# A change to a kernel

A Trainium2 kernel in raw Bass for eight cores. Each change is traced through the code before it is run; then its result is given, and at the end why.

## The inputs

From the reference program:

~~~python
D_MODEL = 1024
BATCH = 8
SEQ = 2048
DEPTH = 4
N_MIXERS = 3
N_A_LAYERS = (DEPTH + 2) // 3
N_B_LAYERS = (DEPTH + 1) // 3
N_C_LAYERS = DEPTH // 3
A_CHUNK = 128
A_GROUPS = 8
A_WIDTH = 3 * D_MODEL
A_GROUP_DIM = A_WIDTH // A_GROUPS
B_WIDTH = D_MODEL
B_WINDOWS = (2, 4, 8, 16)
B_GROUPS = len(B_WINDOWS)
B_GROUP_DIM = B_WIDTH // B_GROUPS
C_WIDTH = D_MODEL
C_KERNEL = 31
MLP_HIDDEN = 4 * D_MODEL
EPS = 1e-6
kernel_name = "interleaved_gmlp_pool_conformer_trunk"
def setup_inputs(seed: int = 0) -> dict:
    key = jax.random.key(seed)
    ks = iter(jax.random.split(key, 32))
    def nrm(shape, scale):
        return jax.random.normal(next(ks), shape, jnp.float32) * scale
    def gain(shape, noise=0.05):
        return 1.0 + nrm(shape, noise)
    na, nb, nc = N_A_LAYERS, N_B_LAYERS, N_C_LAYERS
    return {
        "x": nrm((BATCH, SEQ, D_MODEL), 1.0),
        "norm_mix": gain((DEPTH, D_MODEL)),
        "norm_mlp": gain((DEPTH, D_MODEL)),
        "norm_final": gain((D_MODEL,)),
        "a_w_in": nrm((na, D_MODEL, 2 * A_WIDTH), D_MODEL ** -0.5),
        "a_b_in": nrm((na, 2 * A_WIDTH), 0.01),
        "a_vn_g": gain((na, A_WIDTH)),
        "a_vn_b": nrm((na, A_WIDTH), 0.01),
        "a_w_s": nrm((na, A_GROUPS, A_CHUNK, A_CHUNK), A_CHUNK ** -0.5),
        "a_b_s": gain((na, A_GROUPS, A_CHUNK), 0.1),
        "a_w_out": nrm((na, A_WIDTH, D_MODEL), A_WIDTH ** -0.5),
        "b_w_in": nrm((nb, D_MODEL, B_WIDTH), D_MODEL ** -0.5),
        "b_w_grp": nrm((nb, B_GROUPS, B_GROUP_DIM, B_GROUP_DIM), B_GROUP_DIM ** -0.5),
        "b_b_grp": nrm((nb, B_GROUPS, B_GROUP_DIM), 0.01),
        "b_scale": gain((nb, B_WIDTH), 0.1),
        "b_w_out": nrm((nb, B_WIDTH, D_MODEL), B_WIDTH ** -0.5),
        "c_w_in": nrm((nc, D_MODEL, 2 * C_WIDTH), D_MODEL ** -0.5),
        "c_w_dw": nrm((nc, C_KERNEL, C_WIDTH), C_KERNEL ** -0.5),
        "c_b_dw": nrm((nc, C_WIDTH), 0.01),
        "c_ln_g": gain((nc, C_WIDTH)),
        "c_ln_b": nrm((nc, C_WIDTH), 0.01),
        "c_w_out": nrm((nc, C_WIDTH, D_MODEL), C_WIDTH ** -0.5),
        "m_w1": nrm((DEPTH, D_MODEL, MLP_HIDDEN), D_MODEL ** -0.5),
        "m_w2": nrm((DEPTH, MLP_HIDDEN, D_MODEL), MLP_HIDDEN ** -0.5),
    }
~~~

## The kernel

This version passes the check below. Parts that the changes do not touch are left out, as marked.

~~~python
import numpy as np
from contextlib import ExitStack
import concourse.bass as bass
import concourse.mybir as mybir
from concourse.bass_utils import run_bass_kernel_spmd
F32 = mybir.dt.float32
BF16 = mybir.dt.bfloat16
AF = mybir.ActivationFunctionType
ALU = mybir.AluOpType
D = 1024
KC = 8
AW = 3072
# ... lines 13 to 17 left out
NSLOT = 5
NSQ = 8
SLOT_ELEMS = 4096
# ... lines 21 to 23 left out
    def add(name, ncols):
        nonlocal n
        cols[name] = n
        n += ncols
# ... lines 28 to 41 left out
PCOLS, NPCOL = _pvec_layout()
# ... lines 43 to 45 left out
def build_pvec(inp):
    pv = np.zeros((128, NPCOL), dtype=np.float32)
# ... lines 48 to 58 left out
    put("b_bgrp", np.asarray(inp["b_b_grp"][0]).reshape(-1))
    put("b_scale", inp["b_scale"][0])
    put("c_bdw", inp["c_b_dw"][0])
    put("c_lng", inp["c_ln_g"][0])
    put("c_lnb", inp["c_ln_b"][0])
# ... lines 64 to 78 stand in the diff
    w = w.reshape(*lead, k // 128, 128, f // 512, 512)
# ... lines 80 to 86 stand in the diff
    return {n: np.ascontiguousarray(w) for n, w in out.items()}
class Marks:
    def __init__(self, sems):
# ... lines 90 to 96 left out
    def up(self, sem, *keys, by=1):
        n = self.count.get(sem, 0) + by
        self.count[sem] = n
        for key in keys:
            if self.silent and key in self.at:
                raise ValueError(f"marked twice: {key}")
            self.at[key] = (sem, n)
        return self.sems[sem], by
# ... lines 105 to 112 left out
    def wait_ge(self, key):
        if key is None or self.marks.silent:
            return
        sem, n = self.marks.at[key]
        if self.seen.get(sem, 0) < n:
            self.seen[sem] = n
            self.e.wait_ge(self.marks.sems[sem], n)
class Ring:
    def __init__(self, n):
        self.n = n
        self.of = {}
        self.restart()
    def restart(self):
        self.order = list(range(self.n))
        self.held = [None] * self.n
    def take(self, use, among=None):
        slot = next(s for s in self.order if among is None or s in among)
        self.order.remove(slot)
        self.order.append(slot)
        old, self.held[slot] = self.held[slot], use
        self.of[use] = slot
        return slot, old
NT = 4
S = 512 * NT
PHASES = ("a0", "m0", "b1", "m1", "c2", "m2", "a3", "m3")
def xv(l, mlp=False):
    return 2 * l + (2 if mlp else 1)
def build_program():
    nc = bass.Bass("TRN2", target_bir_lowering=False)
    es = ExitStack()
    dram = {}
    def din(name, shape):
        dram[name] = nc.dram_tensor(name, list(shape), F32, kind="ExternalInput").ap()
    din("x", (D, S))
    din("pvec", (128, NPCOL))
    din("a_w_in", (2, 12, 128, 4096))
    din("a_b_in", (2, 2 * AW))
    din("a_w_s", (2, 8, 128, 128))
    din("a_b_s", (2, 8 * 128))
    din("a_w_out", (2, 4, 2, 128, 3072))
# ... lines 153 to 161 stand in the diff
    def sb(name, shape, dt, stack=es):
        return stack.enter_context(nc.sbuf_tensor(name, list(shape), dt))
    sem_names = ["x_in%d" % i for i in range(10)] + ["pv_in", "consts", "invc", "banks", "stat_mm", "squares", "sq_sum", "comb", "cst", "wgs", "wg_in", "log", "inv_root",
                 "inv", "h", "mh", "relu", "hidden", "x_sum", "brow", "v_bias", "masked", "wmb", "gain_bias", "gelu_v", "v_stat",
                 "aggr", "v_root", "v_inv", "v_norm", "gelu_u", "gate", "gated", "bsp", "halo", "p", "sums", "pooled", "grp",
                 "sig", "glu", "yT", "clear", "spread", "spread_p", "toep0", "toep1", "conv", "conv2", "acc", "mean", "var", "cinv", "cent", "z", "scaled"]
    sem_names += ["w_in%d" % i for i in range(NSLOT)]
    sem_names += ["%s%d" % (n, i) for i in range(2) for n in ("ws_in", "bs_in")]
    sem_names += ["out%d" % i for i in range(16)]
    sems = {n: es.enter_context(nc.semaphore(n)) for n in sem_names}
    mark = Marks(sems)
    up = mark.up
    xT = sb("xT", (128, KC, S), F32)
    pv = sb("pv", (128, NPCOL), F32)
    ident = sb("ident", (128, 128), F32)
# ... lines 177 to 179 left out
    onesm = sb("onesm", (128, 128), BF16)
    epst = sb("epst", (128, 1), F32)
    ring = [sb(f"ring{i}", (128, SLOT_ELEMS), BF16) for i in range(NSLOT)]
    sqs = sb("rsq", (128, NSQ, 512), BF16)
    sqb = [sqs[:, i, :] for i in range(NSQ)]
    sdb = [sb(f"rsd{i}", (128, 512), F32) for i in range(2)]
    hTp = [sb(f"hTp{i}", (128, KC, 512), BF16) for i in range(2)]
    banks = [es.enter_context(nc.psum_tensor(f"bank{i}", [128, 512], F32)) for i in range(8)]
# ... lines 188 to 206 left out
    with ExitStack() as ph:
        b_pext = [sb(f"b_pext{i}", (128, KC, 528), F32, ph) for i in range(2)]
        b_tA = sb("b_tA", (128, KC, 528), F32, ph)
        b_tB = sb("b_tB", (128, 6, 528), F32, ph)
        b_pooled = sb("b_pooled", (128, KC, 512), BF16, ph)
        b_bsp = sb("b_bsp", (128, 8), BF16, ph)
# ... lines 213 to 230 stand in the diff
        return r.of.get(use, 0) if mark.silent else r.of[use]
    def bank(use):
        return banks[slot(bank_ring, use)]
    def w_slot(use, a):
        s = ring[slot(w_ring, use)]
        return s[:].rearrange("p (a b) -> p a b", a=a)
    def pooled(tt):
        return w_slot(("pool2",), 8) if tt == 2 else b_pooled
    def before(l, mlp):
        if mlp:
            return ("x", 7, 3, xv(l))
        return ("x", 7, 3, xv(l - 1, True)) if l else None
    held_sq = {}
# ... lines 244 to 254 left out
    def pe_take(pe, use, among=None):
        i, old = bank_ring.take(use, among)
        if old is not None:
            pe.wait_ge(("drained", old))
        return banks[i]
    def pe_stat(pe, k, parts=(0,)):
        bk = pe_take(pe, ("stat", k))
        for n, i in enumerate(parts):
            pe.wait_ge(("sum", k))
            if i == 7:
                pe.wait_ge(("sq", k, 7))
            mm = pe.e.matmul(bk[:], lhsT=onesm[:], rhs=sqb[i], start=(n == 0), stop=(n == len(parts) - 1))
        mm.then_inc(*up("stat_mm", ("stat", k)))
# ... lines 268 to 375 left out
        for tt in range(NT):
# ... lines 377 to 388 left out
    def pe_mixer_b(pe, l):
# ... lines 390 to 401 left out
        def comb():
            bc = pe_take(pe, ("bc",))
            rest = [i for i in range(8) if i != bank_ring.of[("bc",)]]
            for h in range(2):
# ... lines 406 to 415 left out
                for dc in range(4 * h, 4 * h + 4):
                    for kc in range(KC):
                        mm = pe.e.matmul(bc[:, dc:dc + 1], lhsT=w[:, kc, dc % 4 * 128:(dc % 4 + 1) * 128], rhs=b_bsp[:, kc:kc + 1], start=(kc == 0), stop=(kc == 7))
                keys = [("w_used", ("bo", h))] + ([("bc",)] if h else [])
                mm.then_inc(*up("banks", *keys))
        def o_part(tt):
            src = pooled(tt)
            for dc in range(KC):
                bk = pe_take(pe, ("bo", tt, dc))
# ... lines 425 to 427 left out
                for kc in range(KC):
                    mm = pe.e.matmul(bk[:], lhsT=w[:, kc, dc % 4 * 128:(dc % 4 + 1) * 128], rhs=src[:, kc, :], start=(kc == 0), stop=(kc == 7))
                keys = [("bo", tt, dc)] + ([("w_used", ("Wc", dc // 4))] if tt == 3 and dc % 4 == 3 else [])
                if (tt, dc) == (2, 7):
                    keys.append(("w_used", ("pool2",)))
                mm.then_inc(*up("banks", *keys))
# ... lines 434 to 438 left out
        p_part(2)
        o_part(0)
        p_part(3)
# ... lines 442 to 518 stand in the diff
        for l in range(4):
            (pe_mixer_a, pe_mixer_b, pe_mixer_c)[l % 3](pe, l)
            pe_mlp(pe, l)
    def act_squares(act, k, tt, v, wide=True):
        act.wait_ge(held_sq.get("k"))
        held_sq["k"] = ("stat", k)
        if wide:
            for h in range(2):
                for kc in range(4 * h, 4 * h + 4):
                    act.wait_ge(("x", kc, tt, v))
                act.e.activation(out=sqs[:, 4 * h:4 * h + 4, :], in_=xT[:, 4 * h:4 * h + 4, tt * 512:(tt + 1) * 512], func=AF.Square).then_inc(
                    *up("squares", ("sq", k, 4 * h + 3)))
            return
        for kc in range(KC):
            act.wait_ge(("x", kc, tt, v))
            act.e.activation(out=sqb[kc], in_=xs(kc, tt), func=AF.Square).then_inc(*up("squares", ("sq", k, kc)))
# ... lines 535 to 541 left out
    def act_norm_inv(act, k, also=None):
        i, old = sd_ring.take(k)
        act.wait_ge(also)
        act_inv(act, k, sdb[i][:], ("sd_used", old) if old is not None else None)
    def mlp_inv(l, t):
        return (sdb[slot(sd_ring, ("m", l, t))] if t < 2 else m_inv[t - 2])[:]
    def act_mlp_inv(act, l, t):
        if t < 2:
            act_norm_inv(act, ("m", l, t))
        else:
            act_inv(act, ("m", l, t), m_inv[t - 2][:], before(l, True))
# ... lines 553 to 555 left out
        for kc in range(KC):
# ... lines 557 to 619 left out
        for tt in range(NT):
# ... lines 621 to 638 left out
    def act_mixer_b(act, l):
# ... lines 640 to 651 left out
        def comb():
            for h in range(2):
                w = w_slot(("Wc", h), 8)
                act.wait_ge(wc_old[h])
                for i in range(8):
                    act.wait_ge(("wc", h, i))
                    act.e.activation(out=w[:, i, :], in_=bank(("wc", h, i))[:], func=AF.Copy, scale=0.5 if i < 2 else 1.0).then_inc(*up("comb", ("wcs", h, i), ("drained", ("wc", h, i))))
            act.wait_ge(("bc",))
            act.e.activation(out=b_cst[:], in_=bank(("bc",))[:, 0:8], func=AF.Copy).then_inc(*up("cst", ("cst",), ("drained", ("bc",))))
# ... lines 661 to 666 left out
        for t in range(2):
            act_squares(act, ("m", l, t), t, xv(l))
            act_mlp_gain(act, l, t, ("p", t + 2, 7))
# ... lines 670 to 740 stand in the diff
        for l in range(4):
            (act_mixer_a, act_mixer_b, act_mixer_c)[l % 3](act, l)
            act_mlp(act, l)
    def dve_sum(dve, k):
        dve.wait_ge(("sq", k, 3))
        dve.wait_ge(("sq", k, 7))
        dve.e.tensor_tensor(out=sqs[:, 0:4, :], in0=sqs[:, 0:4, :], in1=sqs[:, 4:8, :], op=ALU.add).then_inc(*up("sq_sum", ("sum4", k)))
        dve.wait_ge(("sum4", k))
        dve.e.tensor_tensor(out=sqs[:, 0:2, :], in0=sqs[:, 0:2, :], in1=sqs[:, 2:4, :], op=ALU.add).then_inc(*up("sq_sum", ("sum2", k)))
        dve.wait_ge(("sum2", k))
        dve.e.tensor_tensor(out=sqs[:, 0, :], in0=sqs[:, 0, :], in1=sqs[:, 1, :], op=ALU.add).then_inc(*up("sq_sum", ("sum", k)))
    def dve_norm(dve, k, hk, gain, tt, v, dst, free):
        sd = sdb[slot(sd_ring, k)]
        g = PCOLS[gain]
        dve.wait_ge(("inv", k))
        dve.wait_ge(("pv",))
        dve.wait_ge(free)
        for kc in range(KC):
            dve.wait_ge(("x", kc, tt, v))
# ... lines 760 to 767 stand in the diff
        dve.e.tensor_tensor(out=xs(dc, tt), in0=bank(use)[:], in1=xs(dc, tt), op=ALU.add).then_inc(
            *up("x_sum", ("x", dc, tt, v), ("drained", use)))
    def dve_final(dve, tt, chunks):
        k = ("f", 3, tt)
        sd = sdb[slot(sd_ring, k)]
        g = PCOLS["norm_final"]
        dve.wait_ge(("inv", k))
        for kc in chunks:
            dve.wait_ge(("x", kc, tt, xv(3, True)))
            keys = [("y", kc, tt)] + ([("sd_used", k)] if kc == 7 else [])
            dve.e.scalar_tensor_tensor(out=xs(kc, tt), in0=xs(kc, tt), scalar=pv[:, g + kc:g + kc + 1], in1=sd[:], op0=ALU.mult, op1=ALU.mult).then_inc(
                *up("scaled", *keys))
    def dve_mlp(dve, l):
        def w1(p, fb):
            for n, (t, fc) in enumerate(w1_order(p, fb)):
# ... lines 783 to 787 left out
                keys = [("sd_used", ("m", l, t))] if f == 31 else []
                dve.e.scalar_tensor_tensor(out=m_rl[n % 2][:], in0=bank(("w1", l, t, f))[:], scalar=0.0, in1=mlp_inv(l, t), op0=ALU.max, op1=ALU.mult).then_inc(
                    *up("relu", ("rl", l, t, f), ("drained", ("w1", l, t, f)), *keys))
        def add(t, dc):
            dve_add(dve, ("w2", l, t, dc), dc, t, xv(l, True))
        free = {}
# ... lines 794 to 848 left out
                        dve.e.scalar_tensor_tensor(out=a_S[:, cj, :], in0=bank(("rs", l, g // 4))[:, g % 4 * 128:(g % 4 + 1) * 128],
                                                   scalar=pv[:, vb + cj:vb + cj + 1], in1=a_bsb[:, g, :], op0=ALU.mult, op1=ALU.add).then_inc(
                            *up("gain_bias", *keys))
# ... lines 852 to 891 left out
        for tt in range(NT):
# ... lines 893 to 909 left out
    def dve_mixer_b(dve, l):
# ... lines 911 to 959 left out
        def add(tt, dc):
            use, v = ("bo", tt, dc), xv(l)
            dve.wait_ge(use)
            dve.wait_ge(("cst",))
            dve.wait_ge(("x", dc, tt, v - 1))
            dve.e.scalar_tensor_tensor(out=xs(dc, tt), in0=bank(use)[:], scalar=b_cst[:, dc:dc + 1], in1=xs(dc, tt), op0=ALU.add, op1=ALU.add).then_inc(
                *up("x_sum", ("x", dc, tt, v), ("drained", use)))
# ... lines 967 to 971 left out
        for kc in range(KC):
# ... lines 973 to 982 left out
        for dc in range(KC):
# ... lines 984 to 988 left out
        for dc in range(5):
# ... lines 990 to 992 left out
        for dc in range(5, KC):
            add(1, dc)
        dve_sum(dve, ("m", l, 0))
        for dc in range(KC):
            add(2, dc)
        dve_sum(dve, ("m", l, 1))
        for dc in range(KC):
# ... lines 1000 to 1086 stand in the diff
            (dve_mixer_a, dve_mixer_b, dve_mixer_c)[l % 3](dve, l)
            dve_mlp(dve, l)
    def load(pool, use, src, among=None):
        i, old = w_ring.take(use, among)
        if old is not None:
            pool.wait_ge(("w_used", old))
# ... lines 1093 to 1103 stand in the diff
                        load(pool, ("w2", l, t, dc), dram["m_w2"][l, dc])
            else:
                for dc in range(KC):
                    load(pool, ("w2", l, p, dc), dram["m_w2"][l, dc])
    def pool_mixer_a(pool, l):
        ia = l // 3
        w_in, w_out = dram["a_w_in"][ia], dram["a_w_out"][ia]
# ... lines 1111 to 1118 left out
        for tt in range(NT):
# ... lines 1120 to 1126 left out
    def pool_mixer_b(pool, l):
        for h in range(2):
            load(pool, ("bi", h), dram["b_w_in"][0, h])
        i, old = w_ring.take(("wgf",))
        pool.wait_ge(("w_used", old))
        pool.e.dma_start(out=ring[i][:].bitcast(F32), in_=dram["b_w_grp"][0], max_dma_last_dim=8192).then_inc(*up("w_in%d" % i, ("w", "wgf"), by=16))
        for h in range(2):
            load(pool, ("bo", h), dram["b_w_out"][0, h])
        _, old = w_ring.take(("Wc", 0), (i,))
        wc_old[0] = ("w_used", old)
        _, old = w_ring.take(("Wc", 1), (w_ring.of[("bo", 0)],))
        wc_old[1] = ("w_used", old)
# ... lines 1139 to 1176 stand in the diff
        pool.e.memset(onesm[:], 1.0 / D).then_inc(*up("consts"))
        pool.e.memset(epst[:], EPS).then_inc(*up("consts"))
        pool.wait_ge(("onesf",))
# ... lines 1180 to 1188 left out
    def sp_program(e):
# ... lines 1190 to 1205 left out
        sp.e.dma_start(out=pv[:], in_=dram["pvec"]).then_inc(*up("pv_in", ("pv",), by=16))
# ... lines 1207 to 1211 left out
        for tt in range(NT):
            for h in range(4):
                sp.wait_ge(("y", 2 * h + 1, tt))
                sp.e.dma_start(out=out_d[h * 256:(h + 1) * 256, tt * 512:(tt + 1) * 512].rearrange("(kc p) s -> p kc s", p=128),
                               in_=xT[:, 2 * h:2 * h + 2, tt * 512:(tt + 1) * 512]).then_inc(*up("out%d" % (tt * 4 + h), ("out", tt, h), by=16))
        for tt in range(NT):
            for h in range(4):
                sp.wait_ge(("out", tt, h))
# ... lines 1220 to 1225 stand in the diff
    for program in (pool_program, sp_program, act_program, pe_program, dve_program):
        program(Silent())
    restart(False)
# ... lines 1229 to 1250 left out
~~~

## The check

Each version is built for the chip and then run in the instruction-level simulator with its race detector on. The run must end, and the outputs must be finite and agree with the reference within bounds. A version can fail by a data race, a semaphore race, a deadlock, NaN or inf, wrong values, a read of memory that it has not written, or a refusal by the build. The simulator fills memory that was never written with NaN and refuses most reads of bytes that still belong to an earlier tile. The race detector takes semaphore waits and drains, with what follows from them, as order. Queue order serves between TensorE's matmuls and transposes, except in the row-tile case below; on another engine it does not order a compute instruction's write after an earlier compute instruction's read, whatever the distance. It also counts as data races, when nothing orders them, two engines on one PSUM bank and 32-partition quadrant, reads included; two matmuls from different row tiles of one tiling mode into one bank and quadrant; and two Pool instructions in which different Q7 cores both read or both write the same 16 partitions, the cores being counted from each operand's start partition. A wait on an engine's compute instruction covers its earlier compute instructions. Most reads of SBUF or PSUM bytes last written under another tensor's name are refused, padding included.

## Change 1, to the kernel above

~~~diff
--- before.py
+++ after.py
@@ -64,15 +64,15 @@
     return pv
 def build_toep(w_dw):
     w = np.asarray(w_dw, dtype=np.float32).reshape(CK, 8, 4, 32)
-    out = np.zeros((4, 32, 8, 2, 32, 32), dtype=np.float32)
+    out = np.zeros((4, 32, 8, 32, 2, 32), dtype=np.float32)
     for t in range(32):
         for to in range(32):
             k0, k1 = CK - 1 - to + t, t - to - 2
             if 0 <= k0 < CK:
-                out[:, t, :, 0, :, to] = w[k0].transpose(1, 0, 2)
+                out[:, t, :, :, 0, to] = w[k0].transpose(1, 0, 2)
             if 0 <= k1 < CK:
-                out[:, t, :, 1, :, to] = w[k1].transpose(1, 0, 2)
-    return np.ascontiguousarray(out.reshape(128, 8, 2 * 32 * 32))
+                out[:, t, :, :, 1, to] = w[k1].transpose(1, 0, 2)
+    return np.ascontiguousarray(out.reshape(128, 16, 1024))
 def rows(w):
     *lead, k, f = w.shape
     n = len(lead)
@@ -80,7 +80,8 @@
     return w.transpose(*range(n), n + 2, n + 1, n, n + 3).reshape(*lead, f // 512, 128, k * 4)
 def build_blocks(inp):
     f = {n: np.asarray(inp[n], dtype=np.float32) for n in DENSE}
-    out = {n: rows(f[n]) for n in ("a_w_in", "b_w_in", "b_w_out", "c_w_in", "c_w_out", "m_w1")}
+    out = {n: rows(f[n]) for n in ("a_w_in", "b_w_in", "b_w_out", "c_w_out", "m_w1")}
+    out["c_w_in"] = f["c_w_in"][0].reshape(8, 128, 2, 8, 128).transpose(3, 1, 2, 0, 4).reshape(8, 128, 2048)
     out["m_w2"] = f["m_w2"].reshape(4, 32, 128, 8, 128).transpose(0, 3, 2, 1, 4).reshape(4, 8, 128, 4096)
     out["a_w_out"] = f["a_w_out"].reshape(2, 2, 12, 128, 4, 256).transpose(0, 4, 1, 3, 2, 5).reshape(2, 4, 2, 128, 3072)
     out["b_w_grp"] = f["b_w_grp"].reshape(4, 256, 2, 128).transpose(3, 0, 2, 1).reshape(1, 128, 2048)
@@ -153,9 +154,9 @@
     din("b_w_in", (1, 2, 128, 4096))
     din("b_w_grp", (1, 128, 2048))
     din("b_w_out", (1, 2, 128, 4096))
-    din("c_w_in", (1, 4, 128, 4096))
+    din("c_w_in", (8, 128, 2048))
     din("c_w_out", (1, 2, 128, 4096))
-    din("toep", (128, 8, 2048))
+    din("toep", (128, 16, 1024))
     din("m_w1", (4, 8, 128, 4096))
     din("m_w2", (4, 8, 128, 4096))
     out_d = nc.dram_tensor("out", [D, S], F32, kind="ExternalOutput").ap()
@@ -213,18 +214,18 @@
         b_cst = sb("b_cst", (128, 8), F32, ph)
         b_fx = sb("b_fx", (128, 2, 16), F32, ph)
     with ExitStack() as ph:
-        c_reg = sb("c_reg", (128, 32768), BF16, ph)
+        c_h = sb("c_h", (128, 2, KC, 512), BF16, ph)
+        c_out4 = sb("c_out4", (128, 4, S), F32, ph)
+        c_yT = sb("c_yT", (128, 3, 64, 32), BF16, ph)
+        c_sg = [sb(f"c_sg{i}", (128, 512), F32, ph) for i in range(2)]
         c_y = sb("c_y", (128, 2, 512), BF16, ph)
-        c_sg = [sb(f"c_sg{i}", (128, 512), F32, ph) for i in range(2)]
-        c_rs1 = sb("c_rs1", (128, 512), F32, ph)
+        c_tp = sb("c_tp", (128, 2, 1024), BF16, ph)
     b_wgs = b_pooled[:].rearrange("p a b -> p (a b)")[:, 0:2048].rearrange("p (a b) -> p a b", a=8)
-    c_yT = [c_reg[:, 16384 + dc * 2048:16384 + (dc + 1) * 2048].rearrange("p (b c) -> p b c", c=32) for dc in range(KC)]
-    c_acc = [c_reg[:, dc * 4096:(dc + 1) * 4096].bitcast(F32) for dc in range(KC)]
-    c_rs = [c_y[:].rearrange("p a b -> p (a b)").bitcast(F32), c_rs1[:]]
-    c_mean = [sdb[0], sdb[1]]
-    c_nr = c_sg
-    c_cT = [h[:].rearrange("p a b -> p (a b)").bitcast(F32) for h in hTp]
-    bank_ring, w_ring, sq_ring, sd_ring = Ring(8), Ring(NSLOT), Ring(NSQ), Ring(2)
+    c_scr = c_yT[:].rearrange("p a b c -> p (a b c)").bitcast(F32)
+    c_mean, c_rs, c_nr = ([c_scr[:, (2 * n + i) * 512:(2 * n + i + 1) * 512] for i in range(2)] for n in range(3))
+    c_cT = sqs[:].rearrange("p a b -> p (a b)").bitcast(F32)
+    c_sq = [sdb[i // 2][:].bitcast(BF16)[:, i % 2 * 512:(i % 2 + 1) * 512] for i in range(4)]
+    bank_ring, w_ring, sq_ring, sd_ring = Ring(8), Ring(NSLOT), Ring(4), Ring(2)
     def xs(kc, tt):
         return xT[:, kc, tt * 512:(tt + 1) * 512]
     def slot(r, use):
@@ -442,77 +443,105 @@
         for tt in range(1, NT):
             o_part(tt)
     LOW, HIGH = (0, 1, 2, 3), (4, 5, 6, 7)
+    GLU_C = [(0, 0), (0, 1), (1, 0), (1, 1), (2, 0), (2, 1), (0, 2), (1, 2), (2, 2), (0, 3), (1, 3), (2, 3)]
+    GLU_C += [(dc, t) for dc in range(3, KC) for t in range(NT)]
+    CONV_C = {10 + 2 * dc + h: [(dc, 2 * h), (dc, 2 * h + 1)] for dc in range(3) for h in range(2)}
+    CONV_C.update({4 * dc + 4 + j: [(dc, j)] for dc in range(3, 7) for j in range(4)})
+    SUMS_C = {12 + 2 * dc + t: (t, dc) for dc in range(3) for t in range(2)}
+    SUMS_C.update({4 * dc + 8 + t: (t, dc) for dc in range(3, 6) for t in range(2)})
+    def c_hT(t):
+        return hTp[t] if t < 2 else c_h[:, t - 2]
+    def c_weight(dc):
+        s = ring[slot(w_ring, ("cwB",) if dc in (2, 3) else ("cwA",))]
+        return s[:, dc % 2 * 2048:(dc % 2 + 1) * 2048].rearrange("p (n k c) -> p n k c", n=2, k=8)
+    def c_toep(hc):
+        return w_slot(("T", hc % 2), 16).rearrange("p c (e o) -> p c e o", e=2)
+    def c_acc(dc):
+        if dc < 4:
+            return c_out4[:, dc, :]
+        if dc < 6:
+            return ring[slot(w_ring, ("cwB",) if dc == 4 else ("X",))][:].bitcast(F32)
+        return c_h[:, dc - 6].rearrange("p a b -> p (a b)").bitcast(F32)
     def pe_mixer_c(pe, l):
-        def glu(tt):
-            for dc in range(KC):
-                for n in ("ca", "cg"):
-                    bk = pe_take(pe, (n, tt, dc))
-                    pe.wait_ge(("w", n, dc // 4))
-                    pe.wait_ge(("h", l, tt, 7))
-                    w = w_slot((n, dc // 4), 8)
-                    for kc in range(KC):
-                        mm = pe.e.matmul(bk[:], lhsT=w[:, kc, dc % 4 * 128:(dc % 4 + 1) * 128], rhs=hTp[tt % 2][:, kc, :], start=(kc == 0), stop=(kc == 7))
-                    mm.then_inc(*up("banks", (n, tt, dc)))
-        def conv(dc):
-            y = c_yT[dc]
-            pe.wait_ge(("spread", dc, 1))
-            pe.wait_ge(("spread", dc, 3))
+        def glu(i):
+            dc, t = GLU_C[i]
+            w = c_weight(dc)
+            for n, name in ((1, "cg"), (0, "ca")):
+                bk = pe_take(pe, (name, i), None if i < 10 else LOW)
+                pe.wait_ge(("w", "cw", dc))
+                pe.wait_ge(("h", l, t, 7))
+                for kc in range(KC):
+                    mm = pe.e.matmul(bk[:], lhsT=w[:, n, kc, :], rhs=c_hT(t)[:, kc, :], start=(kc == 0), stop=(kc == 7))
+                keys = [(name, i)]
+                if name == "ca" and t == 3:
+                    keys += [("cw_used", dc)] + ([("w_used", ("cwA",))] if dc == 7 else [])
+                mm.then_inc(*up("banks", *keys))
+        def conv(dc, j):
+            y, w = c_yT[:, dc % 3], c_toep(2 * dc + j // 2)
+            bk = pe_take(pe, ("cv", dc, j), LOW)
+            pe.wait_ge(("spread", 2 * dc + j // 2))
             pe.wait_ge(("yT", 3, dc))
-            for j in range(4):
-                bk = pe_take(pe, ("cv", dc, j), LOW)
-                for c in range(8):
-                    w0, w1 = (w_slot((n, dc % 2), 32)[:, j * 8 + c, :] for n in ("ca", "cg"))
-                    pe.e.matmul(bk[:, c * 64:(c + 1) * 64], lhsT=w0, rhs=y[:, :, j * 8 + c], start=True, stop=False)
-                    mm = pe.e.matmul(bk[:, c * 64 + 1:(c + 1) * 64], lhsT=w1, rhs=y[:, 0:63, j * 8 + c], start=False, stop=True)
-                keys = [("w_used", (n, dc % 2)) for n in ("ca", "cg")] if j == 3 and dc > 5 else []
-                mm.then_inc(*up("banks", ("cv", dc, j), *keys))
-        def stat(bm, bq, tt, dc):
-            for bk, n in ((bm, "cm"), (bq, "cq")):
+            for c in range(8):
+                cc = j % 2 * 8 + c
+                pe.e.matmul(bk[:, c * 64:(c + 1) * 64], lhsT=w[:, cc, 0, :], rhs=y[:, :, j * 8 + c], start=True, stop=False)
+                mm = pe.e.matmul(bk[:, c * 64 + 1:(c + 1) * 64], lhsT=w[:, cc, 1, :], rhs=y[:, 0:63, j * 8 + c], start=False, stop=True)
+            keys = [("cv", dc, j)] + ([("w_used", ("T", j // 2))] if dc == 7 and j % 2 else [])
+            mm.then_inc(*up("banks", *keys))
+        def stat(tt, dc):
+            for n in ("cm", "cq"):
+                if dc == 0:
+                    pe_take(pe, (n, tt), HIGH if tt < 2 else LOW if tt == 2 else pair2)
+                    if tt == 2:
+                        pair2.append(bank_ring.of[(n, tt)])
                 pe.wait_ge(("sq", (n, tt), dc))
                 keys = [("sq_taken", (n, tt), dc)] + ([(n, tt)] if dc == 7 else [])
-                pe.e.matmul(bk[:], lhsT=onesm[:], rhs=sqb[slot(sq_ring, ((n, tt), dc))], start=(dc == 0), stop=(dc == 7)).then_inc(
+                pe.e.matmul(bank((n, tt))[:], lhsT=onesm[:], rhs=c_sq[slot(sq_ring, ((n, tt), dc))], start=(dc == 0), stop=(dc == 7)).then_inc(
                     *up("stat_mm", *keys))
-        def back0():
-            bks = [pe_take(pe, ("co", 0, dc)) for dc in range(KC)]
+        def back(tt):
+            rest = [i for i in range(8) if i not in pair2]
+            bks = [pe_take(pe, ("co", tt, dc), rest) for dc in range(6)]
             for kc in range(KC):
-                pe.wait_ge(("z", 0, kc))
-                for dc in range(KC):
+                pe.wait_ge(("z", tt, kc))
+                for dc in range(6):
                     pe.wait_ge(("w", "co", dc // 4))
                     w = w_slot(("co", dc // 4), 8)
-                    mm = pe.e.matmul(bks[dc][:], lhsT=w[:, kc, dc % 4 * 128:(dc % 4 + 1) * 128], rhs=hTp[0][:, kc, :], start=(kc == 0), stop=(kc == 7))
+                    mm = pe.e.matmul(bks[dc][:], lhsT=w[:, kc, dc % 4 * 128:(dc % 4 + 1) * 128], rhs=hTp[tt % 2][:, kc, :], start=(kc == 0), stop=(kc == 7))
                     if kc == 7:
-                        mm.then_inc(*up("banks", ("co", 0, dc)))
-        def back(tt):
-            for dc in range(KC):
-                bk = pe_take(pe, ("co", tt, dc))
-                pe.wait_ge(("z", tt, 7))
-                w = w_slot(("co", dc // 4), 8)
+                        mm.then_inc(*up("banks", ("co", tt, dc)))
+                if tt == 0 and kc > 2:
+                    stat(2, kc)
+                if tt == 1:
+                    stat(3, kc)
+            for dc in (6, 7):
+                bk = pe_take(pe, ("co", tt, dc), rest)
+                w = w_slot(("co", 1), 8)
                 for kc in range(KC):
                     mm = pe.e.matmul(bk[:], lhsT=w[:, kc, dc % 4 * 128:(dc % 4 + 1) * 128], rhs=hTp[tt % 2][:, kc, :], start=(kc == 0), stop=(kc == 7))
-                keys = [("co", tt, dc)] + ([("w_used", ("co", dc // 4))] if tt == 3 and dc % 4 == 3 else [])
+                keys = [("co", tt, dc)] + ([("w_used", ("co", 0)), ("w_used", ("co", 1))] if tt == 3 and dc == 7 else [])
                 mm.then_inc(*up("banks", *keys))
-        glu(0)
-        pe_stat(pe, ("n", l, 2))
-        glu(1)
-        pe_stat(pe, ("n", l, 3))
-        glu(2)
-        glu(3)
-        held = [(pe_take(pe, ("cm", tt), HIGH), pe_take(pe, ("cq", tt), HIGH)) for tt in range(2)]
-        for dc in range(KC + 2):
-            if dc < KC:
-                conv(dc)
-            if dc > 1:
-                for tt in range(2):
-                    stat(*held[tt], tt, dc - 2)
-        back0()
-        for tt in (2, 3):
-            bm, bq = pe_take(pe, ("cm", tt)), pe_take(pe, ("cq", tt))
-            for dc in range(KC):
-                stat(bm, bq, tt, dc)
-            back(tt - 1)
-        pe_stat(pe, ("m", l, 0))
-        back(3)
-        pe_stat(pe, ("m", l, 1))
+        pair2 = []
+        for i in range(len(GLU_C)):
+            glu(i)
+            if i in (1, 4):
+                pe_stat(pe, ("n", l, 2 + i // 4))
+            for dc, j in CONV_C.get(i, ()):
+                conv(dc, j)
+            if i - 1 in SUMS_C:
+                stat(*SUMS_C[i - 1])
+        conv(7, 0)
+        conv(7, 1)
+        stat(0, 6)
+        stat(1, 6)
+        conv(7, 2)
+        conv(7, 3)
+        for dc in range(3):
+            stat(2, dc)
+        stat(0, 7)
+        stat(1, 7)
+        for tt in range(NT):
+            back(tt)
+            if tt > 1:
+                pe_stat(pe, ("m", l, tt - 2))
     def pe_program(e):
         pe = Engine(e, mark)
         pe.wait_ge(("consts",))
@@ -670,71 +699,81 @@
             act_mlp_inv(act, l, t)
     def act_mixer_c(act, l):
         bd, lg, lb = PCOLS["c_bdw"], PCOLS["c_lng"], PCOLS["c_lnb"]
-        def glu(tt):
-            for dc in range(KC):
-                act.wait_ge(("cg", tt, dc))
-                act.wait_ge(("glu", tt, dc - 2) if dc > 1 else ("glu", tt - 1, dc + 6) if tt else before(l, False))
-                act.e.activation(out=c_sg[dc % 2][:], in_=bank(("cg", tt, dc))[:], func=AF.Sigmoid).then_inc(
-                    *up("sig", ("sig", tt, dc), ("drained", ("cg", tt, dc))))
-        def evict(dc):
-            for j in (0, 1):
-                act.wait_ge(("cv", dc, j))
-                act.wait_ge(("acc", dc - 2) if dc > 1 else ("cg", 2 + dc, 7))
-                act.e.activation(out=c_cT[dc % 2].rearrange("p (b c) -> p c b", c=32)[:, j * 8:(j + 1) * 8, :],
-                                 in_=bank(("cv", dc, j))[:].rearrange("p (c b) -> p c b", b=64), func=AF.Copy).then_inc(
-                    *up("conv", ("cT", dc, j), ("drained", ("cv", dc, j))))
+        def glu(i):
+            act.wait_ge(("cg", i))
+            act.wait_ge(("glu", i - 2) if i > 1 else before(l, False))
+            act.e.activation(out=c_sg[i % 2][:], in_=bank(("cg", i))[:], func=AF.Sigmoid).then_inc(*up("sig", ("sig", i), ("drained", ("cg", i))))
+        def evict(dc, j):
+            act.wait_ge(("cv", dc, j))
+            act.wait_ge(("acc", dc - 1) if dc else ("stat", ("n", l, 3)))
+            act.e.activation(out=c_cT.rearrange("p (b c) -> p c b", c=32)[:, j * 8:(j + 1) * 8, :],
+                             in_=bank(("cv", dc, j))[:].rearrange("p (c b) -> p c b", b=64), func=AF.Copy).then_inc(
+                *up("conv", ("cT", dc, j), ("drained", ("cv", dc, j))))
         def stat(tt, dc):
             for n, func in (("cm", AF.Identity), ("cq", AF.Square)):
                 i, old = sq_ring.take(((n, tt), dc))
-                act.wait_ge(("sq_taken", *old) if old is not None else ("stat", ("n", l, 3)))
+                act.wait_ge(("sq_taken", *old) if old is not None else ("sd_used", ("n", l, 3)))
                 act.wait_ge(("acc", dc))
-                act.e.activation(out=sqb[i], in_=c_acc[dc][:, tt * 512:(tt + 1) * 512], func=func, bias=pv[:, bd + dc:bd + dc + 1], scale=1.0).then_inc(
+                act.e.activation(out=c_sq[i], in_=c_acc(dc)[:, tt * 512:(tt + 1) * 512], func=func, bias=pv[:, bd + dc:bd + dc + 1], scale=1.0).then_inc(
                     *up("squares", ("sq", (n, tt), dc)))
         def moments(tt):
             act.wait_ge(("cm", tt))
-            act.wait_ge(("cent", tt - 2, 7) if tt > 1 else ("sd_used", ("n", l, 3)))
-            act.e.activation(out=c_mean[tt % 2][:], in_=bank(("cm", tt))[:], func=AF.Copy).then_inc(*up("mean", ("drained", ("cm", tt))))
-            act.wait_ge(("cq", tt))
-            act.wait_ge(("nr", tt - 2, 7) if tt > 1 else ("yT", 3, 7))
-            act.e.activation(out=c_rs[tt % 2], in_=bank(("cq", tt))[:], func=AF.Copy).then_inc(*up("mean", ("mean", tt), ("drained", ("cq", tt))))
-        def ln_root(tt):
+            act.wait_ge(("cent", tt - 2, 7) if tt > 1 else ("cv", 7, 3))
+            act.e.activation(out=c_mean[tt % 2], in_=bank(("cm", tt))[:], func=AF.Copy).then_inc(*up("mean", ("mean", tt)))
+            act.wait_ge(("nr", tt - 2, 7) if tt > 1 else None)
+            act.e.activation(out=c_rs[tt % 2], in_=bank(("cm", tt))[:], func=AF.Square).then_inc(*up("mean", ("msq", tt), ("drained", ("cm", tt))))
+        def root(tt):
             act.wait_ge(("var", tt))
-            act.e.activation(out=c_rs[tt % 2], in_=c_rs[tt % 2], func=AF.Sqrt, bias=epst[:, 0:1], scale=1.0).then_inc(*up("inv_root", ("c_root", tt)))
-        def ln_chunk(tt, dc):
+            act.e.activation(out=c_rs[tt % 2], in_=c_rs[tt % 2], func=AF.Ln, bias=epst[:, 0:1], scale=1.0).then_inc(*up("inv_root", ("c_log", tt)))
+            act.wait_ge(("c_log", tt))
+            act.e.activation(out=c_rs[tt % 2], in_=c_rs[tt % 2], func=AF.Exp, scale=-0.5).then_inc(*up("inv_root", ("cinv", tt)))
+        def silu(tt, dc):
             act.wait_ge(("nr", tt, dc))
-            act.wait_ge(("co", tt - 2, 7) if tt > 1 else ("acc", 7))
-            act.e.activation(out=hTp[tt % 2][:, dc, :], in_=c_nr[dc % 2][:], func=AF.Silu, bias=pv[:, lb + dc:lb + dc + 1], scale=pv[:, lg + dc:lg + dc + 1]).then_inc(
+            act.wait_ge(("co", tt - 2, 7) if tt > 1 else ("ca", 31))
+            act.e.activation(out=hTp[tt % 2][:, dc, :], in_=c_nr[dc % 2], func=AF.Silu, bias=pv[:, lb + dc:lb + dc + 1], scale=pv[:, lg + dc:lg + dc + 1]).then_inc(
                 *up("z", ("z", tt, dc)))
         act_squares(act, ("n", l, 2), 2, xv(l - 1, True))
-        glu(0)
-        act_norm_inv(act, ("n", l, 2))
-        act_squares(act, ("n", l, 3), 3, xv(l - 1, True))
-        glu(1)
-        act_norm_inv(act, ("n", l, 3))
-        held_sq["k"] = ("cq", 3)
-        glu(2)
-        glu(3)
-        for dc in range(KC + 1):
-            if dc < KC:
-                evict(dc)
-            if dc > 0:
-                for tt in range(2):
-                    stat(tt, dc - 1)
-        moments(0)
-        moments(1)
-        for tt in range(NT):
-            ln_root(tt)
+        for i in range(len(GLU_C)):
+            glu(i)
+            if i == 1:
+                act_norm_inv(act, ("n", l, 2))
+                act_squares(act, ("n", l, 3), 3, xv(l - 1, True))
+            if i == 4:
+                act_norm_inv(act, ("n", l, 3))
+            for dc, j in CONV_C.get(i, ()):
+                if j < 2:
+                    evict(dc, j)
+            if i in SUMS_C:
+                stat(*SUMS_C[i])
+        evict(7, 0)
+        evict(7, 1)
+        for tt, dc in ((0, 6), (1, 6), (2, 0), (2, 1), (2, 2), (0, 7), (1, 7)):
+            stat(tt, dc)
+        for f in (moments, root):
+            for tt in range(2):
+                f(tt)
+        for tt in range(2):
             for dc in range(KC):
-                ln_chunk(tt, dc)
-                if tt in (1, 2):
-                    stat(tt + 1, dc)
-            if tt in (1, 2):
-                moments(tt + 1)
+                silu(tt, dc)
+                if tt == 0 and dc > 2:
+                    stat(2, dc)
+                if tt == 1:
+                    stat(3, dc)
+            moments(2 + tt)
+        held_sq["k"] = ("acc", 7)
+        root(2)
+        root(3)
+        for dc in range(KC):
+            silu(2, dc)
+        act_squares(act, ("m", l, 0), 0, xv(l))
+        for dc in range(KC):
+            silu(3, dc)
+            if dc == 3:
+                act_squares(act, ("m", l, 1), 1, xv(l))
+        act.wait_ge(("sq_taken", ("cq", 3), 7))
         for t in range(2):
-            act_squares(act, ("m", l, t), t, xv(l))
+            act_mlp_inv(act, l, t)
             act_mlp_gain(act, l, t, ("co", t + 2, 7))
-            act.wait_ge(("nr", 3, 7))
-            act_mlp_inv(act, l, t)
     def act_program(e):
         act = Engine(e, mark)
         act.wait_ge(("consts",))
@@ -760,8 +799,8 @@
             keys = [(hk, k[1], tt, kc)] + ([("sd_used", k)] if kc == 7 else [])
             dve.e.scalar_tensor_tensor(out=dst[:, kc, :], in0=xs(kc, tt), scalar=pv[:, g + kc:g + kc + 1], in1=sd[:], op0=ALU.mult, op1=ALU.mult).then_inc(
                 *up("h", *keys))
-    def dve_mix_norm(dve, l, tt, free):
-        dve_norm(dve, ("n", l, tt), "h", f"norm_mix{l}", tt, xv(l - 1, True) if l else 0, hTp[tt % 2], free)
+    def dve_mix_norm(dve, l, tt, free, dst=None):
+        dve_norm(dve, ("n", l, tt), "h", f"norm_mix{l}", tt, xv(l - 1, True) if l else 0, hTp[tt % 2] if dst is None else dst, free)
     def dve_add(dve, use, dc, tt, v):
         dve.wait_ge(use)
         dve.wait_ge(("x", dc, tt, v - 1))
@@ -1000,87 +1039,85 @@
             add(3, dc)
     def dve_mixer_c(dve, l):
         bd = PCOLS["c_bdw"]
-        def glu(tt):
-            for dc in range(KC):
-                dve.wait_ge(("ca", tt, dc))
-                dve.wait_ge(("sig", tt, dc))
-                dve.wait_ge(("yT", tt, dc - 2) if dc > 1 else ("yT", tt - 1, dc + 6) if tt else None)
-                dve.e.tensor_tensor(out=c_y[:, dc % 2, :], in0=bank(("ca", tt, dc))[:], in1=c_sg[dc % 2][:], op=ALU.mult).then_inc(
-                    *up("glu", ("glu", tt, dc), ("drained", ("ca", tt, dc))))
-                dve.wait_ge(("glu", tt, dc))
-                dve.e.transpose(out=c_yT[dc][:, tt * 16:(tt + 1) * 16, :].rearrange("p b c -> p (b c)"), in_=c_y[:, dc % 2, :]).then_inc(*up("yT", ("yT", tt, dc)))
+        def glu(i):
+            dc, t = GLU_C[i]
+            dve.wait_ge(("ca", i))
+            dve.wait_ge(("sig", i))
+            dve.wait_ge(("yT_", i - 2) if i > 1 else None)
+            dve.e.tensor_tensor(out=c_y[:, i % 2, :], in0=bank(("ca", i))[:], in1=c_sg[i % 2][:], op=ALU.mult).then_inc(
+                *up("glu", ("glu", i), ("drained", ("ca", i))))
+            dve.wait_ge(("glu", i))
+            dve.wait_ge(("cv", dc - 3, 3) if dc > 2 else None)
+            dve.e.transpose(out=c_yT[:, dc % 3, t * 16:(t + 1) * 16, :].rearrange("p b c -> p (b c)"), in_=c_y[:, i % 2, :]).then_inc(
+                *up("yT", ("yT_", i), ("yT", t, dc)))
         def clear(i):
-            dve.wait_ge(("cg", 3, 3 + 4 * i))
-            for n in ("ca", "cg"):
-                dve.e.memset(w_slot((n, i), 32).rearrange("p a b -> p (a b)").bitcast(F32), 0.0).then_inc(*up("clear", ("clear", n, i)))
-        def spread(dc, q):
-            lo, hi = 32 * q, 32 * q + 32
-            for part, n in enumerate(("ca", "cg")):
-                dve.wait_ge(("toep", dc))
-                dve.wait_ge(("clear", n, dc % 2))
-                dve.wait_ge(("cv", dc - 2, 3) if dc > 1 else None)
-                src = w_slot(("toep", dc), 4)[lo:hi, 2 * (dc % 2) + part, :].rearrange("p (c t) -> p c t", t=32)
-                keys = [("spread", dc, q)] if part else []
-                dve.e.tensor_copy(out=w_slot((n, dc % 2), 32)[lo:hi, :, lo:hi], in_=src).then_inc(*up("spread", *keys))
-        def evict(dc):
-            for j in (2, 3):
-                dve.wait_ge(("cv", dc, j))
-                dve.e.tensor_copy(out=c_cT[dc % 2].rearrange("p (b c) -> p c b", c=32)[:, j * 8:(j + 1) * 8, :],
-                                  in_=bank(("cv", dc, j))[:].rearrange("p (c b) -> p c b", b=64)).then_inc(
-                    *up("conv2", ("cT", dc, j), ("drained", ("cv", dc, j))))
+            dve.wait_ge(c_old[i])
+            dve.e.memset(w_slot(("T", i), 16).rearrange("p a b -> p (a b)").bitcast(F32), 0.0).then_inc(*up("clear", ("clear", i)))
+        def evict(dc, j):
+            dve.wait_ge(("cv", dc, j))
+            dve.wait_ge(("acc", dc - 1) if dc else ("stat", ("n", l, 3)))
+            dve.e.tensor_copy(out=c_cT.rearrange("p (b c) -> p c b", c=32)[:, j * 8:(j + 1) * 8, :],
+                              in_=bank(("cv", dc, j))[:].rearrange("p (c b) -> p c b", b=64)).then_inc(
+                *up("conv2", ("cT", dc, j), ("drained", ("cv", dc, j))))
+        def acc(dc):
             dve.wait_ge(("cT", dc, 1))
             dve.wait_ge(("cT", dc, 3))
-            dve.e.transpose(out=c_acc[dc], in_=c_cT[dc % 2]).then_inc(*up("acc", ("acc", dc)))
-        def ln_head(tt):
-            rs, tmp = c_rs[tt % 2], c_nr[0]
-            dve.wait_ge(("mean", tt))
-            dve.wait_ge(("z", tt - 1, 6) if tt else None)
-            dve.e.tensor_tensor(out=tmp[:], in0=c_mean[tt % 2][:], in1=c_mean[tt % 2][:], op=ALU.mult).then_inc(*up("var", ("mm", tt)))
-            dve.wait_ge(("mm", tt))
-            dve.e.tensor_tensor(out=rs, in0=rs, in1=tmp[:], op=ALU.subtract).then_inc(*up("var", ("var", tt)))
-            dve.wait_ge(("c_root", tt))
-            dve.e.reciprocal(out=rs, in_=rs).then_inc(*up("cinv", ("cinv", tt)))
+            dve.wait_ge({4: ("cw_used", 3), 5: c_old[2], 6: ("ca", 31), 7: ("ca", 31)}.get(dc))
+            dve.e.transpose(out=c_acc(dc), in_=c_cT).then_inc(*up("acc", ("acc", dc)))
+        def var(tt):
+            dve.wait_ge(("msq", tt))
+            dve.wait_ge(("cq", tt))
+            dve.e.tensor_tensor(out=c_rs[tt % 2], in0=bank(("cq", tt))[:], in1=c_rs[tt % 2], op=ALU.subtract).then_inc(
+                *up("var", ("var", tt), ("drained", ("cq", tt))))
         def ln_chunk(tt, dc):
             nr = c_nr[dc % 2]
             dve.wait_ge(("acc", dc))
             dve.wait_ge(("mean", tt))
-            dve.wait_ge(("var", tt))
             dve.wait_ge(("z", tt, dc - 2) if dc > 1 else ("z", tt - 1, dc + 6) if tt else None)
-            dve.e.scalar_tensor_tensor(out=nr[:], in0=c_acc[dc][:, tt * 512:(tt + 1) * 512], scalar=pv[:, bd + dc:bd + dc + 1], in1=c_mean[tt % 2][:],
-                                       op0=ALU.add, op1=ALU.subtract).then_inc(*up("cent", ("cent", tt, dc)))
+            keys = [("cent", tt, dc)] + ([("w_used", ("cwB",) if dc == 4 else ("X",))] if tt == 3 and dc in (4, 5) else [])
+            dve.e.scalar_tensor_tensor(out=nr, in0=c_acc(dc)[:, tt * 512:(tt + 1) * 512], scalar=pv[:, bd + dc:bd + dc + 1], in1=c_mean[tt % 2],
+                                       op0=ALU.add, op1=ALU.subtract).then_inc(*up("cent", *keys))
             dve.wait_ge(("cent", tt, dc))
             dve.wait_ge(("cinv", tt))
-            dve.e.tensor_tensor(out=nr[:], in0=nr[:], in1=c_rs[tt % 2], op=ALU.mult).then_inc(*up("cent", ("nr", tt, dc)))
-        def back(tt):
-            for dc in range(KC):
-                dve_add(dve, ("co", tt, dc), dc, tt, xv(l))
+            dve.e.tensor_tensor(out=nr, in0=nr, in1=c_rs[tt % 2], op=ALU.mult).then_inc(*up("cent", ("nr", tt, dc)))
+        def add(tt, dc):
+            dve_add(dve, ("co", tt, dc), dc, tt, xv(l))
         dve.wait_ge(before(l, False))
-        glu(0)
-        dve_sum(dve, ("n", l, 2))
-        dve_mix_norm(dve, l, 2, ("cg", 0, 7))
-        glu(1)
-        dve_sum(dve, ("n", l, 3))
-        dve_mix_norm(dve, l, 3, ("cg", 1, 7))
-        glu(2)
-        glu(3)
-        for i in range(2):
-            clear(i)
-            spread(i, 2)
-            spread(i, 3)
-        for dc in range(KC):
-            evict(dc)
-            if dc + 2 < KC:
-                spread(dc + 2, 2)
-                spread(dc + 2, 3)
+        for i in range(len(GLU_C)):
+            glu(i)
+            if i < 2:
+                dve_sum(dve, ("n", l, 2 + i)) if i == 0 else dve_mix_norm(dve, l, 2, None, c_hT(2))
+            if i == 1:
+                dve_sum(dve, ("n", l, 3))
+            if i == 3:
+                clear(0)
+                clear(1)
+            if i == 4:
+                dve_mix_norm(dve, l, 3, None, c_hT(3))
+            for dc, j in CONV_C.get(i, ()):
+                if j > 1:
+                    evict(dc, j)
+                if j == 3:
+                    acc(dc)
+        evict(7, 2)
+        evict(7, 3)
+        acc(7)
+        var(0)
+        var(1)
         for tt in range(NT):
-            ln_head(tt)
-            if tt:
-                back(tt - 1)
             for dc in range(KC):
                 ln_chunk(tt, dc)
-        dve_sum(dve, ("m", l, 0))
-        back(3)
+                if tt:
+                    add(tt - 1, dc)
+                if (tt, dc) == (1, 0):
+                    var(2)
+                if (tt, dc) == (3, 0):
+                    dve_sum(dve, ("m", l, 0))
+            if tt == 1:
+                var(3)
         dve_sum(dve, ("m", l, 1))
+        for dc in range(KC):
+            add(3, dc)
     def dve_program(e):
         dve = Engine(e, mark)
         for l in range(4):
@@ -1093,11 +1130,12 @@
         pool.e.dma_start(out=ring[i][0:src.shape[0], 0:src.shape[-1]], in_=src, max_dma_last_dim=8192).then_inc(*up("w_in%d" % i, ("w", *use), by=16))
     wc_old = [None, None]
     pool2_old = [None]
+    c_old = []
     def pool_mlp(pool, l):
         for p in range(2):
             for fb in range(8):
-                among = (w_ring.of[("bo", 1)], w_ring.of[("bi", 1)]) if (l, p) == (1, 0) and fb < 2 else None
-                load(pool, ("w1", l, p, fb), dram["m_w1"][l, fb], among and among[fb:fb + 1])
+                among = {(1, 0, 0): ("bo", 1), (1, 0, 1): ("bi", 1), (2, 0, 0): ("T", 1)}.get((l, p, fb))
+                load(pool, ("w1", l, p, fb), dram["m_w1"][l, fb], among and (w_ring.of[among],))
             if (l, p) == (3, 1):
                 for t in (2, 3):
                     for dc in range(KC):
@@ -1139,38 +1177,43 @@
         _, old = w_ring.take(("pool2",), (w_ring.of[("bi", 0)],))
         pool2_old[0] = ("w_used", old)
     def pool_mixer_c(pool, l):
-        for h in range(2):
-            for n, o in (("ca", 0), ("cg", D)):
-                load(pool, (n, h), dram["c_w_in"][0, o // 512 + h])
-        i, old = w_ring.take(("toep", 0))
-        pool.wait_ge(("w_used", old))
-        for dc in range(KC):
-            w_ring.of[("toep", dc)] = i
-        def toep(dc):
-            pool.wait_ge(("spread", dc - 2, 1) if dc > 1 else None)
-            pool.wait_ge(("spread", dc - 2, 3) if dc > 1 else None)
-            pool.e.dma_start(out=ring[i][:, dc % 2 * 2048:(dc % 2 + 1) * 2048], in_=dram["toep"][:, dc, :], max_dma_last_dim=8192).then_inc(
-                *up("toep%d" % (dc % 2), ("toep", dc), by=16))
-        def spread(dc, q):
-            lo, hi = 32 * q, 32 * q + 32
-            for part, n in enumerate(("ca", "cg")):
-                pool.wait_ge(("toep", dc))
-                pool.wait_ge(("clear", n, dc % 2))
-                pool.wait_ge(("cv", dc - 2, 3) if dc > 1 else None)
-                src = w_slot(("toep", dc), 4)[lo:hi, 2 * (dc % 2) + part, :].rearrange("p (c t) -> p c t", t=32)
-                keys = ([("spread", dc, q)] + ([("w_used", ("toep", 0))] if dc == 7 else [])) if part else []
-                if q == 0:
-                    keys = keys[:1]
-                pool.e.tensor_copy(out=w_slot((n, dc % 2), 32)[lo:hi, :, lo:hi], in_=src).then_inc(*up("spread_p", *keys))
+        def weight(dc):
+            if dc in (0, 2):
+                c_at[dc], old = w_ring.take(("cwB",) if dc else ("cwA",))
+                pool.wait_ge(("w_used", old))
+            i = c_at[2 if dc in (2, 3) else 0]
+            pool.wait_ge(("cw_used", {4: 0, 5: 1, 6: 4, 7: 5}[dc]) if dc > 3 else None)
+            pool.e.dma_start(out=ring[i][:, dc % 2 * 2048:(dc % 2 + 1) * 2048], in_=dram["c_w_in"][dc], max_dma_last_dim=8192).then_inc(
+                *up("w_in%d" % i, ("w", "cw", dc), by=16))
+        def toep(hc):
+            pool.wait_ge(("spread", hc - 2) if hc > 1 else before(l, False))
+            pool.e.dma_start(out=c_tp[:, hc % 2, :], in_=dram["toep"][:, hc, :], max_dma_last_dim=8192).then_inc(*up("toep%d" % (hc % 2), ("toep", hc), by=16))
+        def spread(hc):
+            pool.wait_ge(("toep", hc))
+            pool.wait_ge(("clear", hc % 2))
+            pool.wait_ge(("cv", hc // 2 - 1, hc % 2 * 2 + 1) if hc > 1 else None)
+            for q in range(4):
+                lo, hi = 32 * q, 32 * q + 32
+                dst = ring[slot(w_ring, ("T", hc % 2))][:].rearrange("p (c o) -> p c o", o=128)
+                pool.e.tensor_copy(out=dst[lo:hi, :, lo:hi], in_=c_tp[lo:hi, hc % 2, :].rearrange("p (c o) -> p c o", o=32)).then_inc(
+                    *up("spread_p", *([("spread", hc)] if q == 3 else [])))
+        c_at = {}
+        for dc in range(4):
+            weight(dc)
+        for use in (("T", 0), ("T", 1), ("X",)):
+            c_old.append(("w_used", w_ring.take(use)[1]))
         toep(0)
         toep(1)
-        for dc in range(KC):
-            spread(dc, 0)
-            spread(dc, 1)
-            if dc + 2 < KC:
-                toep(dc + 2)
-        for h in range(2):
-            load(pool, ("co", h), dram["c_w_out"][0, h])
+        for hc in range(16):
+            spread(hc)
+            if hc + 2 < 16:
+                toep(hc + 2)
+            if hc in (1, 9, 11):
+                weight({1: 4, 9: 6, 11: 7}[hc])
+            if hc == 1:
+                weight(5)
+        load(pool, ("co", 0), dram["c_w_out"][0, 0], (w_ring.of[("cwA",)],))
+        load(pool, ("co", 1), dram["c_w_out"][0, 1], (w_ring.of[("T", 0)],))
     def pool_program(e):
         pool = Engine(e, mark)
         pool.e.memset(onesf[:], 1.0).then_inc(*up("consts", ("onesf",)))
@@ -1220,6 +1263,7 @@
     def restart(silent):
         mark.start(silent)
         held_sq.clear()
+        c_old.clear()
         for r in (bank_ring, w_ring, sq_ring, sd_ring):
             r.restart()
     restart(True)
~~~

### Trace

1. Hunks in order.
- `build_toep`: axes become (q, t, dc, c, e, to), reshaped to (128, 16, 1024).
- `build_blocks` and `din`: `c_w_in` becomes (8, 128, 2048), one block per dc; `toep` becomes (128, 16, 1024).
- Buffers: `c_reg` and `c_rs1` go. `c_h`, `c_out4`, `c_yT` (3 slots) and `c_tp` come. `c_scr` views `c_yT`, `c_cT` views `sqs`, `c_sq` views `sdb`; `sq_ring` has 4 slots.
- PE: order tables `GLU_C`, `CONV_C`, `SUMS_C`; banks LOW and HIGH, `pair2`, `rest`.
- ACT: evictions, sums, Ln/Exp root, silu, MLP squares.
- DVE: `dst` in `dve_mix_norm`, glu, clear, evict, acc, var, ln_chunk, add.
- Pool: `weight`, `toep`, `spread`, ring uses `cwA`, `cwB`, `T0`, `T1`, `X`; `c_old`; first w1 slot of layer 2. `restart` clears `c_old`.

2. Toeplitz layout. The reshape gives hc = 2·dc + c//16 and an inner (16, 2, 32) = 1024. `spread` views the slot as (32, 128) and writes `dst[lo:hi, :, lo:hi]` from a (32, 32) source. `c_toep` views the same 4096 elements as (16, 2, 128). With `cc = j % 2 * 8 + c` and half j//2, the channel is 8j + c, matching `y[:, :, j * 8 + c]`. The layout is consistent.

3. Sizes. Per partition: `c_h` 16 KiB, `c_out4` 32, `c_yT` 12, `c_sg` 4, `c_y` 2, `c_tp` 4, in all 70 KiB against 72 before. `c_scr` holds 6144 bf16 = 3072 fp32 = six 512-wide rows. `c_cT` is 2048 fp32 over the 4096 bf16 of `sqs`. Space closes.

4. Does a conv run ahead of its input, or a `c_yT` slot get overwritten early? GLU index 9 is (0,3), and conv dc 0 stands at i = 10 and 11. For dc 3 and up, glu is at i = 4dc + t and, for dc 3 to 6, conv at 4dc + 4 + j. Slot 0 is rewritten by dc 3 at i = 12, behind `dve.wait_ge(("cv", dc - 3, 3) if dc > 2 else None)`, which is cv(0,3) from i = 11. dc 7 at i = 28 waits for cv(4,3) of i = 23. Both directions are covered.

5. `c_cT` on `sqs`. The first evict waits `("stat", ("n", l, 3))`, the last read of the squares; later ones wait `("acc", dc - 1)`. `held_sq["k"] = ("acc", 7)` guards the MLP squares. `c_sq` on `sdb` first waits `("sd_used", ("n", l, 3))`, then `sq_taken`; `("sq_taken", ("cq", 3), 7)` precedes the MLP roots. These are ordered.

6. Accumulator homes. acc(4) in `cwB` waits `("cw_used", 3)`, the last reader of that slot (i = 15). acc(5) waits `c_old[2]`. acc(6) and acc(7) replace `c_h` after `("ca", 31)`. `c_mean` over `c_yT` waits `("cv", 7, 3)`. No reader is left behind.

7. Banks. From i = 10, glu and conv rotate through LOW, each take waiting for `drained` of the use it replaces. HIGH holds cm0, cq0, cm1, cq1 until moments and `var` drain them. (cm,2) and (cq,2) take two LOW banks and (cm,3), (cq,3) reuse those through `pair2`; `rest` gives the other six to back. ACT and PE issue the sums in the same order: (0,6), (1,6), (2,0) to (2,2), (0,7), (1,7). No cycle shows.

8. Ring order. `cwA`, `cwB`, `T0`, `T1`, `X` fill five slots. co 0 goes into `cwA` after glu(31), co 1 into `T0` after conv(7,1), w1 block 0 into `T1` after conv(7,3). Blocks 1 and 2 take `cwB` and `X`, marked used in `ln_chunk(3, 4)` and `(3, 5)`. No wait lacks a mark.

9. Semaphores of the weight loads. `weight(dc)` ends in `*up("w_in%d" % i, ("w", "cw", dc), by=16)`, where i is the slot, while a slot now holds two blocks. For dc = 0, `pool.wait_ge(("w_used", old))` and a DMA; the mark is (w_in_i, n + 16). For dc = 1 the branch `if dc in (0, 2)` is skipped, `c_at[0]` gives the same i, and `("cw_used", ...) if dc > 3 else None` waits for nothing. Its DMA goes out at once, with mark n + 32 on the same semaphore.

10. Is the first wait tied to the first DMA? PE in glu(0) executes `pe.wait_ge(("w", "cw", 0))`, i.e. w_in_i >= n + 16. Nothing orders DMA 1's issue behind that wait or behind DMA 0's completion, since both are queued from Pool back to back. The Trainium skill, on DMA, states that a DMA's 16 is made of up to 16 separate engine completions. It adds that two DMAs in flight sharing a semaphore can let a wait for the first pass on increments of the second; it asks for one semaphore per slot in flight. Here, for example, 10 increments of DMA 0 and 6 of DMA 1 reach n + 16 with part of block 0 still missing. Being on one queue does not help: the same page says that DMAs through one engine are not ordered.

11. Could another wait of PE close it? Before the first matmul glu(0) has only `("w", "cw", 0)`, `("h", l, t, 7)` and the bank's `drained`; none depends on DMA 0. Waiting for both blocks would be safe, but `("w", "cw", 1)` is first waited for at i = 2. The suspicion stands.

12. Other places with the same form. weight(2) and weight(3) share the `cwB` semaphore with no wait between them, and glu(4), dc 2, waits only for the lower value. weight(4) and weight(5) wait for `cw_used` 0 and 1, not for each other's landing, so they can overlap as well. weight(6) and weight(7) are separated by spreads and by `cw_used` 5, which follows the read of block 5. In contrast `toep0` and `toep1` alternate, and each reload waits for the spread that consumed the previous load. Plain `load` has one DMA per slot use, with `w_used` between uses, so the earlier code did not have this pattern.

13. Pool spread. All four quadrants are now written by Pool, each from start 32q on 32 partitions, always the same cores for the same partitions. The wait on q = 3 covers the earlier three. The clears are DVE memsets waited for through `("clear", hc % 2)`. `c_old` must be filled by Pool before DVE is traced; the silent pass does that, and the final emission lines are left out, so nothing is concluded there.

14. Forecast. Layout, slot reuse, banks and progress close. The certain fault is the pair of DMAs on one `w_in` semaphore with a wait at the first 16: the increments that meet it are not fixed. It appears at the start of layer 2's mixer, at the first weight wait, on every schedule as far as the detector is concerned. Wrong weights would be a consequence of it, not the first failure.

Verdict before the run: it fails with a semaphore race (chance of passing: 6 in 100).

### Result

The version failed with a semaphore race.

~~~text
SemaphoreRace: PE (I-17269) waits for semaphore $166 w_in0 >= 496, which can be met by Pool (I-419) (incremented it to 496) and also by Pool (I-420) (incremented it to 512): on hardware the wait may pass after either.
~~~

## Trying a fix

Steps 9 to 11 find the message's fault: PE I-17269 waits for w_in0 >= 496, meant for Pool I-419, while I-420 adds 16 more. Each half slot in flight needs its own semaphore, cwB's pair included. The same change also brings a circular wait. Before its first `stat(3, kc)`, `back(1)` takes six banks, so it needs `drained` of co(0,2) to co(0,7). DVE's add(0,7) follows ln_chunk(1,7), which waits z(1,5). ACT reaches only silu(1,2): its stat(3,2) needs one of four `c_sq` buffers, all held by stats (3,0) and (3,1) until PE reads them. Issuing the eight (3,dc) sums before the bank takes breaks this circle; they need nothing from `back(1)`.

~~~diff
--- before.py
+++ after.py
@@ -168,4 +168,5 @@
                  "sig", "glu", "yT", "clear", "spread", "spread_p", "toep0", "toep1", "conv", "conv2", "acc", "mean", "var", "cinv", "cent", "z", "scaled"]
     sem_names += ["w_in%d" % i for i in range(NSLOT)]
+    sem_names += ["cw_in%d" % i for i in range(4)]
     sem_names += ["%s%d" % (n, i) for i in range(2) for n in ("ws_in", "bs_in")]
     sem_names += ["out%d" % i for i in range(16)]
@@ -499,4 +500,7 @@
                     *up("stat_mm", *keys))
         def back(tt):
+            if tt == 1:
+                for dc in range(KC):
+                    stat(3, dc)
             rest = [i for i in range(8) if i not in pair2]
             bks = [pe_take(pe, ("co", tt, dc), rest) for dc in range(6)]
@@ -511,6 +515,4 @@
                 if tt == 0 and kc > 2:
                     stat(2, kc)
-                if tt == 1:
-                    stat(3, kc)
             for dc in (6, 7):
                 bk = pe_take(pe, ("co", tt, dc), rest)
@@ -1185,5 +1187,5 @@
             pool.wait_ge(("cw_used", {4: 0, 5: 1, 6: 4, 7: 5}[dc]) if dc > 3 else None)
             pool.e.dma_start(out=ring[i][:, dc % 2 * 2048:(dc % 2 + 1) * 2048], in_=dram["c_w_in"][dc], max_dma_last_dim=8192).then_inc(
-                *up("w_in%d" % i, ("w", "cw", dc), by=16))
+                *up("cw_in%d" % (dc % 4), ("w", "cw", dc), by=16))
         def toep(hc):
             pool.wait_ge(("spread", hc - 2) if hc > 1 else before(l, False))
~~~

Blocks 0 to 3 now have four semaphores. Blocks 4 to 7 reuse them only after `cw_used` of 0, 1, 4 and 5, hence after PE's waits for 0 to 3. The moved sums need only ACT's squares and the drains of cm2 and cq2, which come after `back(0)` work alone. Four more semaphores should fit. The remaining risk is a fault further on in the reordered mixer, such as an overlay or values, that the early stop hid. Chance of passing: 83 in 100.

The patched version passed the check.

The pass confirms that no race or deadlock is left in the simulator; the patched version was not run on a chip. The patch cures the shared count, the later pair (6, 7) included. It gives up the interleaving of the (3, dc) sums with the matmuls of `back(1)`. That this move was needed rests on the recount alone.

## Why change 1 failed

Where a wait counts a DMA's increment, an increment that it does not count must be ordered after that wait, or after the increments that the wait counts; block 1's is ordered after neither. The Trainium skill's DMA page gives the reason: two transfers in flight can fill the count jointly. A chip would be harmed, as PE could read weights not yet landed. Before, `load` put one DMA on a slot between `w_used` marks. A circle of waits never ends; before, DVE ran all of `back(tt - 1)` ahead of its `ln_chunk` loop.

The trace in hindsight. The forecast was right, by the right cause; steps 9 to 11 decided it. Step 12 is false where it says that weight(6) and weight(7) "are separated by spreads and by `cw_used` 5": that mark and the cv(4,3) for which `spread(11)` waits are both of i = 23, while PE first waits for block 6 at i = 24. Block 7's DMA could thus be issued while block 6's was in flight, on the same semaphore.

Step 7's "No cycle shows" and step 14's claim that banks and progress close do not survive the recount. They follow which bank each take gets, but not how DVE's adds stand behind `ln_chunk`, and that behind ACT, whose `c_sq` buffers PE frees only inside `back(1)`. The race ended the run before layer 2 came that far, so no run showed this. The pass settles for the simulator slots, banks and progress with the sums moved, and the filling of `c_old` that step 13 left open over left-out lines.

To carry over. When a slot that took one DMA is split into halves with a DMA each, check for every pair, for instance, that the second is issued after the consumer's wait on the first or after some other wait for the first's full count, or that the consumer waits for both halves before it reads either, or that each half has its own semaphore. A mark that frees the second half's bytes does not show that the first half has landed. For progress, follow every small ring through all engines at once: banks alone can look free of a cycle that closes through another ring.
